# A change to a kernel

A Trainium2 kernel in Tile. Each change is traced through the code before it is run; then its result is given, and at the end why.

## The inputs

From the reference program:

~~~python
D_MODEL = 2048
BATCH = 1
SEQ = 256
DEPTH = 1
DEC_BATCH = 8
DEC_SEQ = 1
PAST_LEN = 2048
PAGE_SIZE = 128
RET_HEADS = 8
RET_QK_DIM = 128
RET_V_DIM = 256
RET_CHUNK = 128
ROPE_BASE = 10000.0
ATT_HEADS = 16
ATT_KV_HEADS = 4
HEAD_DIM = 128
GROUP = ATT_HEADS // ATT_KV_HEADS
IDX_HEADS = 16
IDX_DIM = 64
IDX_W_SCALE = (IDX_HEADS ** -0.5) * (IDX_DIM ** -0.5)
TOPK_MAX = 256
Q_BLOCK = 128
D_FF = 5632
EPS = 1e-6
RET_QK_W = RET_HEADS * RET_QK_DIM
RET_V_W = RET_HEADS * RET_V_DIM
ATT_Q_W = ATT_HEADS * HEAD_DIM
ATT_KV_W = ATT_KV_HEADS * HEAD_DIM
IDX_Q_W = IDX_HEADS * IDX_DIM
SPLITS = (RET_QK_W, RET_QK_W, RET_V_W, RET_V_W,
          ATT_Q_W, ATT_KV_W, ATT_KV_W,
          IDX_Q_W, IDX_DIM, IDX_HEADS,
          D_MODEL, D_MODEL)
IN_W = sum(SPLITS)
kernel_name = "retention_dsa_gated_macaron_step"
_take = jax.vmap(lambda a, i: a[i])
_drawn_inputs = setup_inputs
def setup_inputs(seed: int = 0) -> dict:
    key = jax.random.key(seed)
    ks = jax.random.split(key, 32)
    n_pages = PAST_LEN // PAGE_SIZE
    used = DEC_BATCH * n_pages
    n_phys = used + max(1, used // 4)
    nrm = lambda k, shape, scale: jax.random.normal(k, shape, jnp.float32) * scale
    gain = lambda k, n: 1.0 + 0.02 * jax.random.normal(k, (DEPTH, n), jnp.float32)
    page_table = jax.random.permutation(ks[0], n_phys)[:used].reshape(DEC_BATCH, n_pages).astype(jnp.int32)
    return {
        "x_prompt": nrm(ks[1], (BATCH, SEQ, D_MODEL), 1.0),
        "x_sample": nrm(ks[2], (DEC_BATCH, DEC_SEQ, D_MODEL), 1.0),
        "state_ret": nrm(ks[3], (DEPTH, DEC_BATCH, RET_HEADS, RET_QK_DIM, RET_V_DIM), 0.1),
        "cache_k": nrm(ks[4], (DEPTH, n_phys, PAGE_SIZE, ATT_KV_HEADS, HEAD_DIM), 1.0),
        "cache_v": nrm(ks[5], (DEPTH, n_phys, PAGE_SIZE, ATT_KV_HEADS, HEAD_DIM), 1.0),
        "cache_idx_k": nrm(ks[6], (DEPTH, n_phys, PAGE_SIZE, IDX_DIM), 1.0),
        "page_table": page_table,
        "ffn1_norm": gain(ks[7], D_MODEL),
        "ffn1_w1": nrm(ks[8], (DEPTH, D_MODEL, 2 * D_FF), D_MODEL ** -0.5),
        "ffn1_w2": nrm(ks[9], (DEPTH, D_FF, D_MODEL), D_FF ** -0.5),
        "mix_norm": gain(ks[10], D_MODEL),
        "w_in": nrm(ks[11], (DEPTH, D_MODEL, IN_W), D_MODEL ** -0.5),
        "q_norm": gain(ks[12], HEAD_DIM),
        "k_norm": gain(ks[13], HEAD_DIM),
        "ret_norm": gain(ks[14], RET_V_DIM),
        "w_ret_out": nrm(ks[15], (DEPTH, RET_V_W, D_MODEL), RET_V_W ** -0.5),
        "w_att_out": nrm(ks[16], (DEPTH, ATT_Q_W, D_MODEL), ATT_Q_W ** -0.5),
        "w_o": nrm(ks[17], (DEPTH, D_MODEL, D_MODEL), D_MODEL ** -0.5),
        "ffn2_norm": gain(ks[18], D_MODEL),
        "ffn2_w1": nrm(ks[19], (DEPTH, D_MODEL, 2 * D_FF), D_MODEL ** -0.5),
        "ffn2_w2": nrm(ks[20], (DEPTH, D_FF, D_MODEL), D_FF ** -0.5),
    }
def setup_inputs(seed=0):
    import zlib
    import numpy as np
    out = dict(_drawn_inputs(seed))
    spreads = {}
    factors = {'ffn1_norm': 4.031,
     'q_norm': 54.154,
     'k_norm': 7.496,
     'ret_norm': 40.842,
     'ffn2_norm': 7.493}
    for name, (base, spread) in spreads.items():
        noise = np.random.default_rng([zlib.crc32(name.encode()), seed]).standard_normal(out[name].shape)
        drawn = base * np.exp(spread * noise) if base else spread * noise
        out[name] = __import__('jax').numpy.asarray(drawn.astype(out[name].dtype))
    for name, factor in factors.items():
        out[name] = (out[name] * factor).astype(out[name].dtype)
    return out
~~~

## The kernel

This version passes the check below.

~~~python
from contextlib import ExitStack
import numpy as np
import concourse.bass as bass
import concourse.tile as tile
from concourse import mybir
from concourse._compat import with_exitstack
F32 = mybir.dt.float32
F32R = mybir.dt.float32r
I32 = mybir.dt.int32
U32 = mybir.dt.uint32
AF = mybir.ActivationFunctionType
ALU = mybir.AluOpType
AX = mybir.AxisListType
PSUM = bass.MemoryType.PSUM
DRAM = bass.MemoryType.DRAM
P = 128
D = 2048
KB = D // P
TP = 256
NB = 8
T = TP + NB
FF = 5632
FB = FF // P
CHUNKS = ((0, 16), (16, 32), (32, 44))
EPS = 1e-6
RH = 8
RV = 256
AH = 16
KVH = 4
IH = 16
ID = 64
PAST = 2048
PG = 128
NPG = PAST // PG
NEG = -3.0e38
BIG = -1.0e30
DEC_KEEP = 256
PRO_KEEP = 64
SCALE = float(128 ** -0.5)
OFF = dict(rq=0, rk=1024, rv=2048, rg=4096, aq=6144, ak=8192, av=8704, iq=9216, ik=10240, gr=10320, ga=12368)
ORDER = (("iq", 8), ("ak", 4), ("av", 4), ("aq", 16), ("rk", 8), ("rq", 8), ("rv", 16), ("gr", 16), ("rg", 16),
         ("ga", 16))
NQ = 24
AHEAD = 1500
BEHIND = 200
CC = {}
_c = 0
for _n, _w in (("ident", 128), ("cos", T), ("sin", T), ("causal", 384), ("kdec", 16), ("bm8", 8), ("rep", 128),
               ("pages", 16)):
    CC[_n] = (_c, _c + _w)
    _c += _w
CW = _c
GC = dict(g1=(0, 16), gm=(16, 32), g2=(32, 48), gq=(48, 49), gk=(49, 50), grn=(50, 52))
GW = 52
def log_decay():
    return np.log1p(-np.exp2(-5.0 - np.arange(RH, dtype=np.float32))).astype(np.float32)
def const_table():
    c = np.zeros((P, CW), np.float32)
    def put(n, a):
        s, e = CC[n]
        c[:a.shape[0], s:e] = a
    put("ident", np.eye(P, dtype=np.float32))
    half = 64
    inv = np.power(np.float32(10000.0), -np.arange(half, dtype=np.float32) / np.float32(half)).astype(np.float32)
    pos = np.concatenate([np.arange(TP), np.full(NB, PAST)]).astype(np.float32)
    ang = inv[:, None] * pos[None, :]
    put("cos", np.concatenate([np.cos(ang)] * 2, 0))
    put("sin", np.concatenate([np.sin(ang), -np.sin(ang)], 0))
    t = np.arange(P)
    s0 = np.where(t[None, :] <= t[:, None], 0.0, NEG)
    s1 = np.where(np.arange(TP)[None, :] <= t[:, None] + P, 0.0, NEG)
    put("causal", np.concatenate([s0, s1], 1))
    lg = log_decay()
    j = np.arange(TP, dtype=np.float32)
    kd = np.exp(lg[None, :] * (TP - 1.0 - j)[:, None])
    put("kdec", kd.reshape(2, P, RH).transpose(1, 0, 2).reshape(P, 16))
    bm = np.zeros((P, NB))
    bm[np.arange(P), np.arange(P) // IH] = 1.0 / 32.0
    put("bm8", bm)
    rep = np.zeros((P, P))
    for b in range(NB):
        rep[b, b * AH:(b + 1) * AH] = 1.0
    for h in range(IH):
        rep[64 + h, h::IH] = 1.0
    put("rep", rep)
    put("pages", np.tile(np.arange(16), (P, 1)))
    return c
def decay_table():
    lg = log_decay()
    i = np.arange(TP, dtype=np.float32)
    rel = i[None, :] - np.arange(P, dtype=np.float32)[:, None]
    m = np.where(rel >= 0, np.exp(lg[:, None, None] * np.maximum(rel, 0.0)[None]), 0.0)
    return m.astype(np.float32)
@with_exitstack
def layer(ctx: ExitStack, tc: tile.TileContext, xT, gains, consts, dmat, didx, pt, state, cidx, ck, cv,
          w1a, w2a, wik, win, wro, wao, wo, w1b, w2b,
          yT, o_st, o_k, o_v, o_ik, o_sts):
    nc = tc.nc
    lg = log_decay()
    g1 = [float(np.exp(v)) for v in lg]
    cpool = ctx.enter_context(tc.tile_pool(name="cpool", bufs=1))
    qpool = ctx.enter_context(tc.tile_pool(name="qpool", bufs=NQ))
    rawp = ctx.enter_context(tc.tile_pool(name="rawp", bufs=4))
    hip = ctx.enter_context(tc.tile_pool(name="hip", bufs=3))
    lop = ctx.enter_context(tc.tile_pool(name="lop", bufs=3))
    work = ctx.enter_context(tc.tile_pool(name="work", bufs=2))
    small = ctx.enter_context(tc.tile_pool(name="small", bufs=2))
    psm = ctx.enter_context(tc.tile_pool(name="psm", bufs=3, space=PSUM))
    psa = ctx.enter_context(tc.tile_pool(name="psa", bufs=4, space=PSUM))
    dpool = ctx.enter_context(tc.tile_pool(name="dpool", bufs=1, space=DRAM))
    cnt = [0]
    def nm(s):
        cnt[0] += 1
        return f"{s}_{cnt[0]}"
    def quad(dt=F32, shape=(P, 4, T), s="q"):
        return qpool.tile(list(shape), dt, tag="q", name=nm(s))
    def quads(n, dt=F32, s="q"):
        return [quad(dt, s=s) for _ in range(n)]
    def wt(s="w", shape=(P, T), dt=F32, tag="w", bufs=8):
        return work.tile(list(shape), dt, tag=tag, name=nm(s), bufs=bufs)
    def mt(s, shape=(P, 384), dt=F32):
        return work.tile(list(shape), dt, tag="m", name=nm(s), bufs=9)
    def st(shape, dt=F32, tag="s", bufs=4):
        return small.tile(list(shape), dt, tag=tag, name=nm(tag), bufs=bufs)
    def aux():
        return psa.tile([P, 512], F32, tag="aux", name=nm("aux"))
    class Blocks:
        def __init__(self, n, dt=F32, s="b"):
            self.n, self.dt, self.s, self.t = n, dt, s, {}
        def __getitem__(self, i):
            q = i // 4
            if q not in self.t:
                self.t[q] = quad(self.dt, s=self.s)
            return self.t[q][:, i % 4, :]
    G = cpool.tile([P, GW], F32, name="G")
    nc.scalar.dma_start(G, gains)
    X = Blocks(KB, s="x")
    for q in range(4):
        X[4 * q]
        nc.scalar.dma_start(X.t[q], xT[:, 4 * q:4 * q + 4, :])
    C = cpool.tile([P, CW], F32, name="C")
    nc.scalar.dma_start(C, consts)
    def cc(n):
        if n in GC:
            s, e = GC[n]
            return G[:, s:e]
        s, e = CC[n]
        return C[:, s:e]
    ident = cc("ident")
    onesD = cpool.tile([P, P], F32, name="onesD")
    nc.vector.memset(onesD, 1.0 / D)
    ones128 = cpool.tile([P, P], F32, name="ones128")
    nc.vector.memset(ones128, 1.0 / 128)
    ones256 = cpool.tile([P, P], F32, name="ones256")
    nc.vector.memset(ones256, 1.0 / 256)
    ones1 = cpool.tile([P, P], F32, name="ones1")
    nc.vector.memset(ones1, 1.0)
    epst = cpool.tile([P, 1], F32, name="epst")
    nc.vector.memset(epst, EPS)
    ptb = cpool.tile([P, NB, NPG], I32, name="ptb")
    nc.scalar.dma_start(ptb, bass.AP(tensor=pt.tensor, offset=pt.offset, ap=[[0, P], [NPG, NB], [1, NPG]]))
    ptf = cpool.tile([P, NB, NPG], F32, name="ptf")
    nc.vector.tensor_copy(ptf, ptb)
    did = cpool.tile([P, 1], F32, name="did")
    nc.scalar.dma_start(did, didx)
    kix = cpool.tile([P, 4, NPG], I32, name="kix")
    for s in range(2):
        r = slice(64 * s, 64 * s + 64)
        nc.vector.tensor_scalar(kix[r], ptf[r, s::2, :], 64.0, did[r], op0=ALU.mult, op1=ALU.add)
    xs = dpool.tile([P, KB, T], F32, name="xs")
    gs = dpool.tile([2, KB, P, T], F32, name="gs")
    ats = dpool.tile([P, AH, TP], F32, name="atsd")
    vs = dpool.tile([NB, RH * RV], F32, name="vs")
    def ahead():
        return tc.high_priority(offset=AHEAD)
    lo_turn = [0]
    lo_pool = [0]
    def mblock(src, nk, hi, lo, m=P):
        ps = psm.tile([P, 512], F32, tag="ps", name=nm("ps"))
        for c0 in range(0, nk, 8):
            n = min(8, nk - c0)
            wr = rawp.tile([P, 8, P], F32, tag="wr", name=nm("wr"))
            wh = hip.tile([P, 8, P], F32R, tag="wh", name=nm("wh"))
            wl = lop.tile([P, 8, P], F32R, tag="wl", name=nm("wl"))
            lo_turn[0] += 1
            eng = nc.gpsimd if lo_pool[0] and lo_turn[0] % lo_pool[0] == 0 else nc.vector
            with ahead():
                nc.sync.dma_start(wr[:, :n, :m], src[:, c0:c0 + n, :])
                nc.scalar.activation(wh[:, :n, :m], wr[:, :n, :m], AF.Copy)
                eng.tensor_sub(wl[:, :n, :m], wr[:, :n, :m], wh[:, :n, :m])
            for k in range(n):
                g = c0 + k
                nc.tensor.matmul(ps[:m, :T], wh[:, k, :m], hi[g], start=g == 0, stop=False)
                nc.tensor.matmul(ps[:m, :T], wh[:, k, :m], lo[g], start=False, stop=False)
                nc.tensor.matmul(ps[:m, :T], wl[:, k, :m], hi[g], start=False, stop=g == nk - 1)
        return ps[:m, :T]
    def newton(y, ms, t):
        nc.vector.tensor_tensor(t, y, y, op=ALU.mult)
        nc.vector.scalar_tensor_tensor(t, t, -0.5, ms, op0=ALU.mult, op1=ALU.mult)
        nc.vector.scalar_tensor_tensor(y, t, 1.5, y, op0=ALU.add, op1=ALU.mult)
    def newton_pool(y, ms, t):
        y3 = mt("y3", ms.shape)
        nc.scalar.activation(ms, ms, AF.Copy, scale=-0.5)
        nc.scalar.activation(y3, y, AF.Copy, scale=1.5)
        nc.gpsimd.tensor_mul(t, y, y)
        nc.gpsimd.tensor_mul(t, t, ms)
        nc.gpsimd.tensor_mul(t, t, y)
        nc.gpsimd.tensor_add(y, t, y3)
    def rsqrt(src, y, ms, t):
        nc.vector.tensor_scalar(ms, src, EPS, None, op0=ALU.add)
        nc.scalar.activation(t, ms, AF.Sqrt)
        nc.vector.reciprocal(y, t)
        newton(y, ms, t)
    class Norm:
        def __init__(self, gain):
            self.gain = cc(gain)
            self.hi = Blocks(KB, F32R, "hi")
            self.lo = Blocks(KB, F32R, "lo")
            self.acc = wt("acc", tag="acc", bufs=2)
        def add(self, k, x):
            g = self.gain[:, k:k + 1]
            nc.scalar.activation(self.hi[k], x, AF.Copy, scale=g)
            nc.vector.scalar_tensor_tensor(self.lo[k], x, g, self.hi[k], op0=ALU.mult, op1=ALU.subtract)
        def square(self, k, x):
            if k == 0:
                nc.scalar.activation(self.acc, x, AF.Square)
            else:
                sq = wt("sq")
                nc.scalar.activation(sq, x, AF.Square)
                nc.gpsimd.tensor_add(self.acc, self.acc, sq)
        def done(self):
            ps = aux()
            nc.tensor.matmul(ps[:, :T], onesD, self.acc, start=True, stop=True)
            ms, t = wt("ms"), wt("t")
            self.rstd = wt("rstd", tag="rstd", bufs=2)
            rsqrt(ps[:, :T], self.rstd, ms, t)
            return self.rstd
    def split(v, hi, lo):
        nc.scalar.activation(hi, v, AF.Copy)
        nc.vector.tensor_sub(lo, v, hi)
    def ffn(norm, w1, w2, out):
        for ci, (j0, j1) in enumerate(CHUNKS):
            n = j1 - j0
            hh, hl = Blocks(n, F32R, "hh"), Blocks(n, F32R, "hl")
            for j in range(j0, j1):
                pg = mblock(w1[2 * j], KB, norm.hi, norm.lo)
                if j == 0:
                    rstd = norm.done()
                g = wt("g")
                nc.vector.tensor_mul(g, pg, rstd)
                s = wt("s")
                nc.scalar.activation(s, g, AF.Silu)
                s2 = wt("s2")
                nc.gpsimd.tensor_mul(s2, s, rstd)
                pu = mblock(w1[2 * j + 1], KB, norm.hi, norm.lo)
                h = wt("h")
                nc.vector.tensor_mul(h, pu, s2)
                split(h, hh[j - j0], hl[j - j0])
            for m in range(KB):
                ps = mblock(w2[m][:, j0:j1, :], n, hh, hl)
                out(m, ps, ci == len(CHUNKS) - 1)
    norm = Norm("g1")
    for k in range(KB):
        norm.add(k, X[k])
    for k in range(KB):
        norm.square(k, X[k])
    mixn = Norm("gm")
    def out1(m, ps, last):
        with ahead():
            nc.vector.scalar_tensor_tensor(X[m], ps, 0.5, X[m], op0=ALU.mult, op1=ALU.add)
        if last:
            with ahead():
                mixn.add(m, X[m])
                mixn.square(m, X[m])
            if m % 4 == 3:
                nc.scalar.dma_start(xs[:, m - 3:m + 1, :], X.t[m // 4])
    ffn(norm, w1a, w2a, out1)
    lo_pool[0] = 2
    KT = [[quad(shape=(P, 1024 + h), s="kt") for h in range(2)] for _ in range(4)]
    kt_order = [(p, 8 * h + i) for h in range(2) for p in range(4) for i in range(8)]
    def load_kt(n):
        for _ in range(n):
            p, pg = kt_order.pop(0)
            o = (pg % 8) * PG
            nc.gpsimd.indirect_dma_start(out=KT[p][pg // 8][:, o:o + PG], out_offset=None, in_=cidx,
                                         in_offset=bass.IndirectOffsetOnAxis(ap=kix[:, p, pg:pg + 1], axis=0))
    def mixblock(src, m=P):
        return mblock(src, KB, mixn.hi, mixn.lo, m)
    blocks = {}
    b0 = 0
    for n, c in ORDER:
        for i in range(c):
            blocks[n, i] = win[b0]
            b0 += 1
    ps = mixblock(wik, 80)
    rstd = mixn.done()
    cosr = wt("cosr", tag="cosr", bufs=1)
    sinr = wt("sinr", tag="sinr", bufs=1)
    nc.gpsimd.tensor_mul(cosr, cc("cos"), rstd)
    nc.gpsimd.tensor_mul(sinr, cc("sin"), rstd)
    ik2 = wt("ik2", tag="ik2", bufs=1)
    nc.vector.tensor_mul(ik2[:64], ps[:64], rstd[:64])
    iw = wt("iw", tag="iw", bufs=1)
    nc.vector.tensor_mul(iw[64:80], ps[64:80], rstd[64:80])
    nc.scalar.activation(ik2[64:], ik2[:64], AF.Copy)
    nc.scalar.dma_start(o_ik, ik2[:64])
    IQ = Blocks(8, s="iq")
    for i in range(8):
        ps = mixblock(blocks["iq", i])
        nc.vector.tensor_mul(IQ[i], ps, rstd)
        load_kt(8)
    tasks, slow = [], []
    owed = [0.0, 0.0]
    def run_one(q):
        while q:
            try:
                with tc.high_priority(offset=-BEHIND):
                    next(q[0])
                return
            except StopIteration:
                q.pop(0)
    def step(n=1.0, m=0.0):
        for i, (q, r) in enumerate(((tasks, n), (slow, m))):
            owed[i] += r
            while owed[i] >= 1.0:
                owed[i] -= 1.0
                run_one(q)
    def drain(q):
        while q:
            run_one(q)
    pbias = wt("pbias", shape=(P, 384), tag="pbias", bufs=1)
    def prompt_index():
        pw = aux()
        wtok = st([P, 2, IH], tag="wtok", bufs=1)
        for tt in range(2):
            nc.tensor.transpose(pw[:, IH * tt:IH * tt + IH], iw[64:80, P * tt:P * tt + P], ident[64:80, 64:80])
        nc.vector.tensor_scalar(wtok.rearrange("p a b -> p (a b)"), pw[:, :2 * IH], 1.0 / 32.0, None, op0=ALU.mult)
        sc = mt("isc")
        cur = cc("causal")
        for h in range(IH):
            r = slice(64 * (h % 2), 64 * (h % 2) + 64)
            pi = aux()
            for tt, c0, n in ((0, 0, 128), (1, 128, 256)):
                nc.tensor.matmul(pi[:, c0:c0 + n], IQ[h // 2][r, P * tt:P * tt + P], ik2[r, :n], start=True, stop=True)
            rl = mt("rl")
            nc.scalar.activation(rl, pi[:, :384], AF.Relu)
            for tt, c0, n in ((0, 0, 128), (1, 128, 256)):
                nc.vector.scalar_tensor_tensor(sc[:, c0:c0 + n], rl[:, c0:c0 + n], wtok[:, tt, h:h + 1],
                                               cur[:, c0:c0 + n], op0=ALU.mult, op1=ALU.add)
            cur = sc
            yield
        wk = mt("iwk")
        for tt, c0, n in ((0, 0, 128), (1, 128, 256)):
            src = sc
            for r in range(PRO_KEEP // 8):
                m8 = st([P, 8], tag="m8")
                nc.vector.max(m8, src[:, c0:c0 + n])
                nc.vector.match_replace(out=wk[:, c0:c0 + n], in_to_replace=m8, in_values=src[:, c0:c0 + n],
                                        imm_value=NEG)
                src = wk
                if r % 4 == 3:
                    yield
        nc.vector.tensor_tensor(pbias, wk, sc, op=ALU.is_equal)
        nc.vector.tensor_scalar(pbias, pbias, NEG, None, op0=ALU.mult)
        yield
    dec = {}
    def decode_index():
        for p in range(4):
            for s in range(2):
                r = slice(64 * s, 64 * s + 64)
                nc.vector.tensor_copy(KT[p][1][r, 1024:1025], ik2[r, TP + 2 * p + s:TP + 2 * p + s + 1])
        qs = st([P, NB, IH], tag="qs", bufs=1)
        nc.vector.memset(qs, 0.0)
        for s in range(2):
            for par in range(2):
                for hq in range(2):
                    IQ[4 * hq]
                    src = IQ.t[hq][64 * par:64 * par + 64, :, TP + s::2].rearrange("p h b -> p b h")
                    nc.vector.tensor_copy(qs[64 * s:64 * s + 64, s::2, 8 * hq + par:8 * hq + 8:2], src)
        qz = st([P, 4, NB, IH], tag="qz", bufs=1)
        nc.vector.memset(qz, 0.0)
        for p in range(4):
            nc.vector.tensor_copy(qz[:, p, 2 * p:2 * p + 2, :], qs[:, 2 * p:2 * p + 2, :])
        pw = aux()
        nc.tensor.matmul(pw[:, :NB], cc("rep")[64:80], iw[64:80, TP:], start=True, stop=True)
        w8 = st([P, NB], tag="w8", bufs=1)
        nc.vector.tensor_mul(w8, pw[:, :NB], cc("bm8"))
        S8 = wt("S8", shape=(NB, PAST + 1), tag="S8", bufs=1)
        yield
        for c0, n in ((0, 512), (512, 512), (1024, 512), (1536, 513)):
            pi = aux()
            for a, w in (((0, min(n, 512)), (512, 1)) if n > 512 else ((0, n),)):
                if a == 512:
                    pi = aux()
                half, o = (0, c0) if c0 < 1024 else (1, c0 - 1024)
                for p in range(4):
                    nc.tensor.matmul(pi[:, :w], qz[:, p].rearrange("p b h -> p (b h)"),
                                     KT[p][half][:, o + a:o + a + w], start=p == 0, stop=p == 3)
                rl = mt("drl", (P, 512))
                nc.scalar.activation(rl[:, :w], pi[:, :w], AF.Relu)
                p8 = aux()
                nc.tensor.matmul(p8[:NB, :w], w8, rl[:, :w], start=True, stop=True)
                nc.scalar.activation(S8[:, c0 + a:c0 + a + w], p8[:NB, :w], AF.Copy)
                yield
        iu = st([NB, DEC_KEEP], U32, tag="iu", bufs=1)
        for r in range(DEC_KEEP // 8):
            m8 = st([NB, 8], tag="m88")
            nc.vector.max(m8, S8)
            nc.vector.max_index(iu[:, 8 * r:8 * r + 8], m8, S8)
            if r < DEC_KEEP // 8 - 1:
                nc.vector.match_replace(out=S8, in_to_replace=m8, in_values=S8, imm_value=NEG)
            yield
        uf = st([NB, DEC_KEEP], tag="uf", bufs=1)
        nc.vector.tensor_copy(uf, iu)
        b8 = st([NB, DEC_KEEP + 1], tag="b8", bufs=1)
        nc.vector.tensor_scalar(b8[:, :DEC_KEEP], uf, PAST - 0.5, BIG, op0=ALU.is_ge, op1=ALU.mult)
        mx = st([NB, 1], tag="mx8")
        nc.vector.tensor_reduce(mx, uf, axis=AX.X, op=ALU.max)
        nc.vector.tensor_scalar(b8[:, DEC_KEEP:], mx, PAST - 0.5, BIG, op0=ALU.is_lt, op1=ALU.mult)
        pb = aux()
        nc.tensor.matmul(pb[:, :DEC_KEEP + 1], cc("rep")[:NB], b8, start=True, stop=True)
        dbias = wt("dbias", tag="dbias", bufs=1)[:, :DEC_KEEP + 1]
        nc.scalar.activation(dbias, pb[:, :DEC_KEEP + 1], AF.Copy)
        pi = aux()
        for tt in range(2):
            nc.tensor.transpose(pi[:, NB * tt:NB * tt + NB], uf[:, P * tt:P * tt + P], ident[:NB, :NB])
        idc = st([P, 16], tag="idc", bufs=1)
        nc.vector.tensor_scalar(idc, pi[:, :16], PAST - 1.0, None, op0=ALU.min)
        ii = st([P, 16], I32, tag="ii", bufs=1)
        nc.vector.tensor_copy(ii, idc)
        nc.vector.tensor_single_scalar(ii, ii, 7, op=ALU.arith_shift_right)
        pgf = st([P, 16], tag="pgf", bufs=1)
        nc.vector.tensor_copy(pgf, ii)
        oh = st([P, 16, NPG], tag="oh", bufs=1)
        nc.vector.tensor_tensor(oh, cc("pages")[:, None, :].to_broadcast([P, 16, NPG]),
                                pgf[:, :, None].to_broadcast([P, 16, NPG]), op=ALU.is_equal)
        for tt in range(2):
            nc.vector.tensor_mul(oh[:, NB * tt:NB * tt + NB], oh[:, NB * tt:NB * tt + NB], ptf)
        ph = st([P, 16], tag="ph", bufs=1)
        nc.vector.tensor_reduce(ph, oh, axis=AX.X, op=ALU.add)
        nc.vector.tensor_sub(ph, ph, pgf)
        rowi = st([P, 16], I32, tag="rowi", bufs=1)
        nc.vector.scalar_tensor_tensor(rowi, ph, float(PG), idc, op0=ALU.mult, op1=ALU.add)
        dec.update(rowi=rowi, dbias=dbias)
        yield
    KN = Blocks(KVH, s="kn")
    VN = quad(shape=(P, 2, 512), s="vn")
    QN = Blocks(AH, s="qn")
    ATS = st([P, AH, NB], tag="ats", bufs=1)
    QS = st([P, AH, NB], tag="qsmp", bufs=1)
    KS = st([P, KVH, NB], tag="ksmp", bufs=1)
    VSELF = st([P, KVH, NB], tag="vself", bufs=1)
    def qknorm(raw, gain, mul):
        for i in (0, 2):
            ss, y, t = (mt(n, (P, 2, T)) for n in ("ss", "y", "t"))
            for j in range(2):
                sq = wt("sq")
                nc.scalar.activation(sq, raw[:, i + j, :], AF.Square)
                pq = aux()
                nc.tensor.matmul(pq[:, :T], ones128, sq, start=True, stop=True)
                nc.scalar.activation(ss[:, j, :], pq[:, :T], AF.Identity, bias=epst)
            nc.scalar.activation(t, ss, AF.Sqrt)
            nc.vector.reciprocal(y, t)
            newton_pool(y, ss, t)
            r = raw[:, i:i + 2, :]
            nc.vector.scalar_tensor_tensor(r, r, gain, y, op0=ALU.mult, op1=ALU.mult)
            if mul is not None:
                nc.vector.tensor_scalar(r, r, mul, None, op0=ALU.mult)
    def k_task():
        qknorm(KN.t[0], cc("gk"), None)
        nc.scalar.dma_start(o_k, KN.t[0])
        nc.vector.tensor_copy(KS, KN.t[0][:, :, TP:])
        yield
    def v_task(VT):
        nc.scalar.dma_start(o_v, VT)
        nc.vector.tensor_copy(VSELF, VT[:, :, TP:])
        for tt in range(2):
            pv = aux()
            for i in range(4):
                nc.tensor.transpose(pv[:, P * i:P * i + P], VT[:, i, P * tt:P * tt + P], ident)
            nc.scalar.activation(VN[:, tt, :], pv, AF.Copy)
        yield
    def q_task(g):
        qknorm(QN.t[g], cc("gq"), SCALE)
        nc.vector.tensor_copy(QS[:, 4 * g:4 * g + 4, :], QN.t[g][:, :, TP:])
        yield
    def prompt_attention(g):
        kn = KN[g]
        sm = {}
        mx = st([P, 8], tag="pmx")
        for i in range(4):
            h = 4 * g + i
            pa = aux()
            for tt, c0, n in ((0, 0, 128), (1, 128, 256)):
                nc.tensor.matmul(pa[:, c0:c0 + n], QN[h][:, P * tt:P * tt + P], kn[:, :n], start=True, stop=True)
            s = mt("psc")
            nc.vector.tensor_add(s, pa[:, :384], pbias)
            for tt, c0, n in ((0, 0, 128), (1, 128, 256)):
                nc.vector.tensor_reduce(mx[:, 2 * i + tt:2 * i + tt + 1], s[:, c0:c0 + n], axis=AX.X, op=ALU.max)
            sm[i] = s
            yield
        nm8 = st([P, 8], tag="pnm")
        nc.vector.tensor_scalar(nm8, mx, -1.0, None, op0=ALU.mult)
        sums = st([P, 8], tag="psum8")
        for i in range(4):
            for tt, c0, n in ((0, 0, 128), (1, 128, 256)):
                c = 2 * i + tt
                nc.scalar.activation(sm[i][:, c0:c0 + n], sm[i][:, c0:c0 + n], AF.Exp, bias=nm8[:, c:c + 1],
                                     accum_out=sums[:, c:c + 1])
        rc = st([P, 8], tag="prc")
        nc.vector.reciprocal(rc, sums)
        yield
        for i in range(4):
            h = 4 * g + i
            pp = sm[i]
            for tt, c0, n in ((0, 0, 128), (1, 128, 256)):
                c = 2 * i + tt
                nc.vector.tensor_scalar(pp[:, c0:c0 + n], pp[:, c0:c0 + n], rc[:, c:c + 1], None, op0=ALU.mult)
            pT = aux()
            for a in range(3):
                nc.tensor.transpose(pT[:, P * a:P * a + P], pp[:, P * a:P * a + P], ident)
            pts = mt("pts")
            nc.scalar.activation(pts, pT[:, :384], AF.Copy)
            po = aux()
            vsl = slice(P * g, P * g + P)
            nc.tensor.matmul(po[:, :P], VN[:, 0, vsl], pts[:, :P], start=True, stop=True)
            nc.tensor.matmul(po[:, P:TP], VN[:, 0, vsl], pts[:, P:2 * P], start=True, stop=False)
            nc.tensor.matmul(po[:, P:TP], VN[:, 1, vsl], pts[:, 2 * P:], start=False, stop=True)
            at = wt("att")
            nc.scalar.activation(at[:, :TP], po[:, :TP], AF.Copy)
            nc.scalar.dma_start(ats[:, h, :], at[:, :TP])
            yield
    def gather(src, b, s):
        t = quad(shape=(P, 2, 512), s=s)
        for tt in range(2):
            c = NB * tt + b
            nc.gpsimd.indirect_dma_start(out=t[:, tt, :], out_offset=None, in_=src,
                                         in_offset=bass.IndirectOffsetOnAxis(ap=dec["rowi"][:, c:c + 1], axis=0))
        return t
    def decode_attention():
        sT = psa.tile([P, 512], F32, tag="sT", name=nm("sT"), bufs=1)
        own = st([P, NB, KVH, 4], tag="own", bufs=1)
        for g in range(KVH):
            nc.vector.tensor_mul(own[:, :, g, :].rearrange("p b i -> p i b"), QS[:, 4 * g:4 * g + 4, :],
                                 KS[:, g:g + 1, :].to_broadcast([P, 4, NB]))
        yield
        for b in range(NB):
            kb = gather(ck, b, "kb")
            for tt in range(2):
                pk = aux()
                for g in range(KVH):
                    nc.tensor.transpose(pk[:, P * g:P * g + P], kb[:, tt, P * g:P * g + P], ident)
                kt = mt("dkt", (P, 512))
                nc.scalar.activation(kt, pk, AF.Copy)
                for g in range(KVH):
                    o = 128 * tt + 16 * b + 4 * g
                    nc.tensor.matmul(sT[:, o:o + 4], kt[:, P * g:P * g + P], QS[:, 4 * g:4 * g + 4, b],
                                     start=True, stop=True)
            yield
        sTs = mt("sTs", (P, TP))
        nc.scalar.activation(sTs, sT[:, :TP], AF.Copy)
        pd = aux()
        for tt in range(2):
            nc.tensor.transpose(pd[:, P * tt:P * tt + P], sTs[:, P * tt:P * tt + P], ident)
        nc.tensor.matmul(pd[:, TP:TP + 1], own.rearrange("p b g i -> p (b g i)"), ones1[:, :1], start=True, stop=True)
        sd = mt("sd", (P, DEC_KEEP + 1))
        nc.vector.tensor_add(sd, pd[:, :DEC_KEEP + 1], dec["dbias"])
        mx = st([P, 1], tag="dmx")
        nc.vector.tensor_reduce(mx, sd, axis=AX.X, op=ALU.max)
        nc.vector.tensor_scalar(mx, mx, -1.0, None, op0=ALU.mult)
        sm = st([P, 1], tag="dsm")
        nc.scalar.activation(sd, sd, AF.Exp, bias=mx, accum_out=sm)
        rc = st([P, 1], tag="drc")
        nc.vector.reciprocal(rc, sm)
        nc.vector.tensor_scalar(sd, sd, rc, None, op0=ALU.mult)
        pp = aux()
        for tt in range(2):
            nc.tensor.transpose(pp[:, P * tt:P * tt + P], sd[:, P * tt:P * tt + P], ident)
        pts = mt("dpt", (P, TP))
        nc.scalar.activation(pts, pp[:, :TP], AF.Copy)
        dg = mt("dg", (P, P))
        nc.vector.tensor_scalar(dg, ident, sd[:, DEC_KEEP:], None, op0=ALU.mult)
        pw = aux()
        nc.tensor.matmul(pw[:, :P], ones1, dg, start=True, stop=True)
        ow = mt("ow", (P, NB, KVH, 4))
        pw4 = pw[:, :P].rearrange("p (b g i) -> p b g i", b=NB, g=KVH)
        for g in range(KVH):
            nc.vector.tensor_mul(ow[:, :, g, :], pw4[:, :, g, :], VSELF[:, g, :, None].to_broadcast([P, NB, 4]))
        yield
        oT = psa.tile([P, 512], F32, tag="sT", name=nm("oT"), bufs=1)
        for b in range(NB):
            vb = gather(cv, b, "vb")
            for g in range(KVH):
                o = 16 * b + 4 * g
                for tt in range(2):
                    nc.tensor.matmul(oT[:, o:o + 4], vb[:, tt, P * g:P * g + P],
                                     pts[:, P * tt + o:P * tt + o + 4], start=tt == 0, stop=tt == 1)
            yield
        oT4 = oT[:, :P].rearrange("p (b g i) -> p g i b", b=NB, g=KVH)
        for g in range(KVH):
            nc.vector.tensor_add(ATS[:, 4 * g:4 * g + 4, :], oT4[:, g], ow[:, :, g, :].rearrange("p b i -> p i b"))
        yield
    tasks.append(prompt_index())
    slow.append(decode_index())
    for i in range(4):
        ps = mixblock(blocks["ak", i])
        nc.vector.tensor_mul(KN[i], ps, rstd)
        step(1, 1.5)
    tasks.insert(0, k_task())
    VT = quad(s="vt")
    for i in range(4):
        ps = mixblock(blocks["av", i])
        nc.vector.tensor_mul(VT[:, i, :], ps, rstd)
        step(2, 0.5)
    tasks.insert(0, v_task(VT))
    for i in range(AH):
        ps = mixblock(blocks["aq", i])
        nc.vector.tensor_mul(QN[i], ps, rstd)
        if i % 4 == 3:
            tasks.insert(0, q_task(i // 4))
        step(1.5, 0.5)
    drain(tasks)
    for g in range(KVH):
        tasks.append(prompt_attention(g))
    RK = Blocks(RH, s="rk")
    RQ = Blocks(RH, s="rq")
    def rotary(ps, out, mul):
        a, b = wt("ra"), wt("rb")
        nc.vector.scalar_tensor_tensor(a, ps, mul, cosr, op0=ALU.mult, op1=ALU.mult)
        nc.vector.scalar_tensor_tensor(b[:64], ps[64:], mul, sinr[64:], op0=ALU.mult, op1=ALU.mult)
        nc.vector.scalar_tensor_tensor(b[64:], ps[:64], mul, sinr[:64], op0=ALU.mult, op1=ALU.mult)
        nc.gpsimd.tensor_add(out, a, b)
    for i in range(RH):
        ps = mixblock(blocks["rk", i])
        rotary(ps, RK[i], SCALE)
        step(1, 0.5)
    for i in range(RH):
        ps = mixblock(blocks["rq", i])
        rotary(ps, RQ[i], 1.0)
        step(1, 0.5)
    VR = [quad(shape=(P, 2, 512), s="vr") for _ in range(4)]
    for i in range(16):
        ps = mixblock(blocks["rv", i])
        v = wt("rv")
        nc.vector.tensor_mul(v, ps, rstd)
        pv = aux()
        for tt in range(2):
            nc.tensor.transpose(pv[:, P * tt:P * tt + P], v[:, P * tt:P * tt + P], ident)
        nc.tensor.transpose(pv[:NB, TP:TP + P], v[:, TP:], ident)
        nc.scalar.activation(VR[i // 4][:, :, P * (i % 4):P * (i % 4) + P],
                             pv[:, :TP].rearrange("p (a b) -> p a b", a=2), AF.Copy)
        if i % 4 == 0:
            v8 = mt("v8", (NB, 512))
        nc.scalar.activation(v8[:, P * (i % 4):P * (i % 4) + P], pv[:NB, TP:TP + P], AF.Copy)
        if i % 4 == 3:
            nc.scalar.dma_start(vs[:, 512 * (i // 4):512 * (i // 4) + 512], v8)
        step(1.5, 0.5)
    drain(tasks)
    slow.append(decode_attention())
    RO = Blocks(16, s="ro")
    def retention_decode():
        po = psa.tile([P, RH, 2, NB], F32, tag="sT", name=nm("pod"), bufs=1)
        for b in range(NB):
            for hf in range(2):
                sb = quad(shape=(P, 4, RV), s="sb")
                nc.scalar.dma_start(sb, state[b, 4 * hf:4 * hf + 4].rearrange("h d e -> d h e"))
                vb = quad(shape=(P, 4, RV), s="vbc")
                nc.scalar.dma_start(vb.rearrange("p h e -> p (h e)"),
                                    vs[b:b + 1, 1024 * hf:1024 * hf + 1024].to_broadcast([P, 1024]))
                for i in range(4):
                    h = 4 * hf + i
                    kv = mt("kv", (P, RV))
                    nc.scalar.activation(kv, vb[:, i, :], AF.Copy, scale=RK[h][:, TP + b:TP + b + 1])
                    nc.vector.scalar_tensor_tensor(sb[:, i, :], sb[:, i, :], g1[h], kv, op0=ALU.mult, op1=ALU.add)
                    for e in range(2):
                        nc.tensor.matmul(po[:, h, e, b:b + 1], sb[:, i, P * e:P * e + P],
                                         RQ[h][:, TP + b:TP + b + 1], start=True, stop=True)
                nc.scalar.dma_start(o_sts[b, 4 * hf:4 * hf + 4].rearrange("h d e -> d h e"), sb)
                yield
        for h in range(RH):
            for e in range(2):
                nc.vector.tensor_copy(RO[2 * h + e][:, TP:], po[:, h, e, :])
        yield
    def retention_prompt():
        for h in range(RH):
            dm = mt("dm", (P, TP))
            nc.scalar.dma_start(dm, dmat[h])
            k, q = RK[h], RQ[h]
            v = VR[h // 2]
            o = RV * (h % 2)
            pk = aux()
            for tt in range(2):
                nc.tensor.transpose(pk[:, P * tt:P * tt + P], k[:, P * tt:P * tt + P], ident)
            kd = mt("kd", (P, TP))
            kdec = cc("kdec")
            for tt in range(2):
                nc.scalar.activation(kd[:, P * tt:P * tt + P], pk[:, P * tt:P * tt + P], AF.Copy,
                                     scale=kdec[:, 8 * tt + h:8 * tt + h + 1])
            p_s = aux()
            nc.tensor.matmul(p_s[:, :TP], k[:, :P], q[:, :TP], start=True, stop=True)
            nc.tensor.matmul(p_s[:, TP:TP + P], k[:, P:TP], q[:, P:TP], start=True, stop=True)
            ss = mt("rs")
            nc.vector.tensor_mul(ss[:, :TP], p_s[:, :TP], dm)
            nc.vector.tensor_mul(ss[:, TP:], p_s[:, TP:384], dm[:, :P])
            yield
            for e in range(2):
                po = aux()
                vo = slice(o + P * e, o + P * e + P)
                nc.tensor.matmul(po[:, :TP], v[:, 0, vo], ss[:, :TP], start=True, stop=False)
                nc.tensor.matmul(po[:, P:TP], v[:, 1, vo], ss[:, TP:], start=False, stop=True)
                nc.scalar.activation(RO[2 * h + e][:, :TP], po[:, :TP], AF.Copy)
            pst = aux()
            for tt in range(2):
                nc.tensor.matmul(pst[:, :RV], kd[:, P * tt:P * tt + P], v[:, tt, o:o + RV], start=tt == 0,
                                 stop=tt == 1)
            so = mt("so", (P, RV))
            nc.vector.tensor_copy(so, pst[:, :RV])
            nc.scalar.dma_start(o_st[h], so)
            yield
    def group_norm():
        for hq in range(4):
            ss, y, t = (mt(n, (P, 2, T)) for n in ("ss", "y", "t"))
            for i in range(2):
                h = 2 * hq + i
                pq = aux()
                for e in range(2):
                    sq = wt("sq")
                    nc.scalar.activation(sq, RO[2 * h + e], AF.Square)
                    nc.tensor.matmul(pq[:, :T], ones256, sq, start=e == 0, stop=e == 1)
                nc.scalar.activation(ss[:, i, :], pq[:, :T], AF.Identity, bias=epst)
            nc.scalar.activation(t, ss, AF.Sqrt)
            nc.vector.reciprocal(y, t)
            newton_pool(y, ss, t)
            for i in range(2):
                h = 2 * hq + i
                for e in range(2):
                    nc.vector.scalar_tensor_tensor(RO[2 * h + e], RO[2 * h + e], cc("grn")[:, e:e + 1], y[:, i, :],
                                                   op0=ALU.mult, op1=ALU.mult)
            yield
    tasks += [retention_prompt(), retention_decode(), group_norm()]
    def gate(i, n, which):
        ps = mixblock(blocks[n, i])
        g = wt("g")
        nc.vector.tensor_mul(g, ps, rstd)
        s = wt("s")
        nc.scalar.activation(s, g, AF.Sigmoid)
        nc.scalar.dma_start(gs[which, i], s)
    for i in range(16):
        gate(i, "gr", 0)
        step(2.5, 0.5)
    drain(tasks)
    RHI, RLO = Blocks(16, F32R, "rhi"), Blocks(16, F32R, "rlo")
    for i in range(16):
        ps = mixblock(blocks["rg", i])
        g = wt("g")
        nc.vector.tensor_mul(g, ps, rstd)
        s = wt("s")
        nc.scalar.activation(s, g, AF.Silu)
        r = wt("r")
        nc.gpsimd.tensor_mul(r, s, RO[i])
        split(r, RHI[i], RLO[i])
        step(0, 1.0)
    for i in range(16):
        gate(i, "ga", 1)
        step(0, 1.0)
    drain(slow)
    MG = Blocks(16, s="mg")
    AHI, ALO = Blocks(16, F32R, "ahi"), Blocks(16, F32R, "alo")
    MHI, MLO = Blocks(16, F32R, "mhi"), Blocks(16, F32R, "mlo")
    def sgate(which, i):
        t = wt("sg", tag="sg", bufs=3)
        nc.scalar.dma_start(t, gs[which, i])
        return t
    ATT = Blocks(16, s="att")
    for q in range(4):
        ATT[4 * q]
        nc.scalar.dma_start(ATT.t[q][:, :, :TP], ats[:, 4 * q:4 * q + 4, :])
        nc.gpsimd.tensor_copy(ATT.t[q][:, :, TP:], ATS[:, 4 * q:4 * q + 4, :])
    for m in range(KB):
        ps = mblock(wro[m], 16, RHI, RLO)
        nc.vector.tensor_mul(MG[m], ps, sgate(0, m))
        split(ATT[m], AHI[m], ALO[m])
    for m in range(KB):
        ps = mblock(wao[m], 16, AHI, ALO)
        t = wt("at")
        nc.vector.tensor_mul(t, ps, sgate(1, m))
        t2 = wt("at2")
        nc.gpsimd.tensor_add(t2, t, MG[m])
        split(t2, MHI[m], MLO[m])
    lo_pool[0] = 0
    X = Blocks(KB, s="x")
    for q in range(4):
        X[4 * q]
        nc.scalar.dma_start(X.t[q], xs[:, 4 * q:4 * q + 4, :])
    norm = Norm("g2")
    for m in range(KB):
        ps = mblock(wo[m], 16, MHI, MLO)
        nc.vector.tensor_add(X[m], ps, X[m])
        with ahead():
            norm.add(m, X[m])
            norm.square(m, X[m])
    def out2(m, ps, last):
        nc.vector.scalar_tensor_tensor(X[m], ps, 0.5, X[m], op0=ALU.mult, op1=ALU.add)
        if last:
            nc.scalar.dma_start(yT[:, m, :], X[m])
    ffn(norm, w1b, w2b, out2)
_OUTS = (((P, KB, T), "o_y"), ((RH, P, RV), "o_st"), ((P, KVH, T), "o_k"), ((P, KVH, T), "o_v"), ((ID, T), "o_ik"),
         ((NB, RH, P, RV), "o_sts"))
def _blocks(w):
    k, m = w.shape
    return np.ascontiguousarray(w.reshape(k // P, P, m // P, P).transpose(2, 1, 0, 3))
def _layout(inp):
    a = {n: np.asarray(v) for n, v in inp.items()}
    x = np.concatenate([a["x_prompt"][0], a["x_sample"][:, 0]], 0)
    r = {"xT": np.ascontiguousarray(x.reshape(T, KB, P).transpose(2, 1, 0))}
    c = np.zeros((P, GW), np.float32)
    for n, key, w in (("g1", "ffn1_norm", 16), ("gm", "mix_norm", 16), ("g2", "ffn2_norm", 16), ("gq", "q_norm", 1),
                      ("gk", "k_norm", 1), ("grn", "ret_norm", 2)):
        s, e = GC[n]
        c[:, s:e] = a[key][0].reshape(w, P).T
    r["gains"] = c
    r["consts"] = const_table()
    r["dmat"] = decay_table()
    r["didx"] = (np.arange(P) % 64).astype(np.float32)[:, None]
    r["pt"] = a["page_table"]
    r["state"] = a["state_ret"][0]
    r["cidx"] = np.ascontiguousarray(a["cache_idx_k"][0].transpose(0, 2, 1)).reshape(-1, PG)
    r["ck"] = a["cache_k"][0].reshape(-1, KVH * P)
    r["cv"] = a["cache_v"][0].reshape(-1, KVH * P)
    def w1(w):
        return np.ascontiguousarray(w.reshape(KB, P, 2, FB, P).transpose(3, 2, 1, 0, 4)).reshape(2 * FB, P, KB, P)
    r["w1a"] = w1(a["ffn1_w1"][0])
    r["w2a"] = _blocks(a["ffn1_w2"][0])
    w = a["w_in"][0]
    r["wik"] = np.ascontiguousarray(w[:, OFF["ik"]:OFF["ik"] + 80].reshape(KB, P, 80).transpose(1, 0, 2))
    r["win"] = np.concatenate([_blocks(w[:, OFF[n]:OFF[n] + P * k]) for n, k in ORDER], 0)
    r["wro"] = _blocks(a["w_ret_out"][0])
    r["wao"] = _blocks(a["w_att_out"][0])
    r["wo"] = _blocks(a["w_o"][0])
    r["w1b"] = w1(a["ffn2_w1"][0])
    r["w2b"] = _blocks(a["ffn2_w2"][0])
    return r
def kernel(**inputs):
    import concourse.bacc as bacc
    from concourse.bass_utils import run_bass_kernel_spmd
    arrays = {n: np.ascontiguousarray(v) for n, v in _layout(inputs).items()}
    nc = bacc.Bacc("TRN2", target_bir_lowering=False, num_devices=1)
    args = [nc.dram_tensor(n, v.shape, mybir.dt.from_np(v.dtype), kind="ExternalInput").ap()
            for n, v in arrays.items()]
    args += [nc.dram_tensor(n, s, F32, kind="ExternalOutput").ap() for s, n in _OUTS]
    with tile.TileContext(nc, schedule_with_timeline_sim=True) as tc:
        layer(tc, *args)
    o = run_bass_kernel_spmd(nc, [arrays], core_ids=[0]).results[0]
    y = o["o_y"].transpose(2, 1, 0).reshape(T, D)
    k = o["o_k"].transpose(2, 1, 0)
    v = o["o_v"].transpose(2, 1, 0)
    ik = o["o_ik"].T
    f = np.ascontiguousarray
    return (f(y[None, :TP]), f(y[TP:, None]), o["o_st"][None, None], f(k[None, None, :TP]), f(v[None, None, :TP]),
            f(ik[None, None, :TP]), o["o_sts"][None], f(k[None, TP:, None]), f(v[None, TP:, None]),
            f(ik[None, TP:, None]))
~~~

## The check

Each version is built for the chip and then run in the instruction-level simulator with its race detector on. The run must end, and the outputs must be finite and agree with the reference within bounds. A version can fail by a data race, a semaphore race, a deadlock, NaN or inf, wrong values, a read of memory that it has not written, or a refusal by the build. The simulator fills memory that was never written with NaN and refuses most reads of bytes that still belong to an earlier tile. Tile gives a tile its slot at its first write; tiles of one tag take their slots in the order in which the code first writes them, while other ready work may be reordered; a deadlock over slots is found when the kernel is built.

## Change 1, to the kernel above

~~~diff
--- before.py
+++ after.py
@@ -38,11 +38,11 @@
 PRO_KEEP = 64
 SCALE = float(128 ** -0.5)
 OFF = dict(rq=0, rk=1024, rv=2048, rg=4096, aq=6144, ak=8192, av=8704, iq=9216, ik=10240, gr=10320, ga=12368)
-ORDER = (("iq", 8), ("ak", 4), ("av", 4), ("aq", 16), ("rk", 8), ("rq", 8), ("rv", 16), ("gr", 16), ("rg", 16),
-         ("ga", 16))
+ORDER = (("iq", 8), ("ak", 4), ("av", 4), ("aq", 16), ("rk", 8), ("rq", 8), ("rv", 16), ("gr", 16), ("ga", 16),
+         ("rg", 16))
 NQ = 24
 AHEAD = 1500
-BEHIND = 200
+BEHIND = 60
 CC = {}
 _c = 0
 for _n, _w in (("ident", 128), ("cos", T), ("sin", T), ("causal", 384), ("kdec", 16), ("bm8", 8), ("rep", 128),
@@ -106,8 +106,9 @@
     work = ctx.enter_context(tc.tile_pool(name="work", bufs=2))
     small = ctx.enter_context(tc.tile_pool(name="small", bufs=2))
     psm = ctx.enter_context(tc.tile_pool(name="psm", bufs=3, space=PSUM))
-    psa = ctx.enter_context(tc.tile_pool(name="psa", bufs=4, space=PSUM))
+    psa = ctx.enter_context(tc.tile_pool(name="psa", bufs=3, space=PSUM))
     dpool = ctx.enter_context(tc.tile_pool(name="dpool", bufs=1, space=DRAM))
+    print("free", tile.free_sbuf_bytes_per_partition(tc))
     cnt = [0]
     def nm(s):
         cnt[0] += 1
@@ -124,6 +125,8 @@
         return small.tile(list(shape), dt, tag=tag, name=nm(tag), bufs=bufs)
     def aux():
         return psa.tile([P, 512], F32, tag="aux", name=nm("aux"))
+    def auxm():
+        return psa.tile([P, 512], F32, tag="auxm", name=nm("auxm"), bufs=1)
     class Blocks:
         def __init__(self, n, dt=F32, s="b"):
             self.n, self.dt, self.s, self.t = n, dt, s, {}
@@ -174,7 +177,7 @@
     def ahead():
         return tc.high_priority(offset=AHEAD)
     lo_turn = [0]
-    lo_pool = [0]
+    lo_pool = [()]
     def mblock(src, nk, hi, lo, m=P):
         ps = psm.tile([P, 512], F32, tag="ps", name=nm("ps"))
         for c0 in range(0, nk, 8):
@@ -183,7 +186,7 @@
             wh = hip.tile([P, 8, P], F32R, tag="wh", name=nm("wh"))
             wl = lop.tile([P, 8, P], F32R, tag="wl", name=nm("wl"))
             lo_turn[0] += 1
-            eng = nc.gpsimd if lo_pool[0] and lo_turn[0] % lo_pool[0] == 0 else nc.vector
+            eng = nc.gpsimd if lo_turn[0] % 4 in lo_pool[0] else nc.vector
             with ahead():
                 nc.sync.dma_start(wr[:, :n, :m], src[:, c0:c0 + n, :])
                 nc.scalar.activation(wh[:, :n, :m], wr[:, :n, :m], AF.Copy)
@@ -194,6 +197,9 @@
                 nc.tensor.matmul(ps[:m, :T], wh[:, k, :m], lo[g], start=False, stop=False)
                 nc.tensor.matmul(ps[:m, :T], wl[:, k, :m], hi[g], start=False, stop=g == nk - 1)
         return ps[:m, :T]
+    def root(ms, y, t):
+        nc.scalar.activation(t, ms, AF.Ln)
+        nc.scalar.activation(y, t, AF.Exp, scale=-0.5)
     def newton(y, ms, t):
         nc.vector.tensor_tensor(t, y, y, op=ALU.mult)
         nc.vector.scalar_tensor_tensor(t, t, -0.5, ms, op0=ALU.mult, op1=ALU.mult)
@@ -208,8 +214,7 @@
         nc.gpsimd.tensor_add(y, t, y3)
     def rsqrt(src, y, ms, t):
         nc.vector.tensor_scalar(ms, src, EPS, None, op0=ALU.add)
-        nc.scalar.activation(t, ms, AF.Sqrt)
-        nc.vector.reciprocal(y, t)
+        root(ms, y, t)
         newton(y, ms, t)
     class Norm:
         def __init__(self, gain):
@@ -229,7 +234,7 @@
                 nc.scalar.activation(sq, x, AF.Square)
                 nc.gpsimd.tensor_add(self.acc, self.acc, sq)
         def done(self):
-            ps = aux()
+            ps = auxm()
             nc.tensor.matmul(ps[:, :T], onesD, self.acc, start=True, stop=True)
             ms, t = wt("ms"), wt("t")
             self.rstd = wt("rstd", tag="rstd", bufs=2)
@@ -275,7 +280,6 @@
             if m % 4 == 3:
                 nc.scalar.dma_start(xs[:, m - 3:m + 1, :], X.t[m // 4])
     ffn(norm, w1a, w2a, out1)
-    lo_pool[0] = 2
     KT = [[quad(shape=(P, 1024 + h), s="kt") for h in range(2)] for _ in range(4)]
     kt_order = [(p, 8 * h + i) for h in range(2) for p in range(4) for i in range(8)]
     def load_kt(n):
@@ -308,13 +312,13 @@
     for i in range(8):
         ps = mixblock(blocks["iq", i])
         nc.vector.tensor_mul(IQ[i], ps, rstd)
-        load_kt(8)
+        load_kt(5)
     tasks, slow = [], []
     owed = [0.0, 0.0]
     def run_one(q):
         while q:
             try:
-                with tc.high_priority(offset=-BEHIND):
+                with tc.high_priority(offset=-BEHIND if q is tasks else -6 * BEHIND):
                     next(q[0])
                 return
             except StopIteration:
@@ -443,6 +447,8 @@
         nc.vector.scalar_tensor_tensor(rowi, ph, float(PG), idc, op0=ALU.mult, op1=ALU.add)
         dec.update(rowi=rowi, dbias=dbias)
         yield
+    gqs = st([P, 1], tag="gqs", bufs=1)
+    nc.vector.tensor_scalar(gqs, cc("gq"), SCALE, None, op0=ALU.mult)
     KN = Blocks(KVH, s="kn")
     VN = quad(shape=(P, 2, 512), s="vn")
     QN = Blocks(AH, s="qn")
@@ -450,7 +456,7 @@
     QS = st([P, AH, NB], tag="qsmp", bufs=1)
     KS = st([P, KVH, NB], tag="ksmp", bufs=1)
     VSELF = st([P, KVH, NB], tag="vself", bufs=1)
-    def qknorm(raw, gain, mul):
+    def qknorm(raw, gain):
         for i in (0, 2):
             ss, y, t = (mt(n, (P, 2, T)) for n in ("ss", "y", "t"))
             for j in range(2):
@@ -459,15 +465,12 @@
                 pq = aux()
                 nc.tensor.matmul(pq[:, :T], ones128, sq, start=True, stop=True)
                 nc.scalar.activation(ss[:, j, :], pq[:, :T], AF.Identity, bias=epst)
-            nc.scalar.activation(t, ss, AF.Sqrt)
-            nc.vector.reciprocal(y, t)
+            root(ss, y, t)
             newton_pool(y, ss, t)
             r = raw[:, i:i + 2, :]
             nc.vector.scalar_tensor_tensor(r, r, gain, y, op0=ALU.mult, op1=ALU.mult)
-            if mul is not None:
-                nc.vector.tensor_scalar(r, r, mul, None, op0=ALU.mult)
     def k_task():
-        qknorm(KN.t[0], cc("gk"), None)
+        qknorm(KN.t[0], cc("gk"))
         nc.scalar.dma_start(o_k, KN.t[0])
         nc.vector.tensor_copy(KS, KN.t[0][:, :, TP:])
         yield
@@ -481,7 +484,7 @@
             nc.scalar.activation(VN[:, tt, :], pv, AF.Copy)
         yield
     def q_task(g):
-        qknorm(QN.t[g], cc("gq"), SCALE)
+        qknorm(QN.t[g], gqs)
         nc.vector.tensor_copy(QS[:, 4 * g:4 * g + 4, :], QN.t[g][:, :, TP:])
         yield
     def prompt_attention(g):
@@ -605,13 +608,15 @@
     for i in range(4):
         ps = mixblock(blocks["ak", i])
         nc.vector.tensor_mul(KN[i], ps, rstd)
-        step(1, 1.5)
+        load_kt(6)
+        step(2, 1.0)
+    lo_pool[0] = (0, 1, 2)
     tasks.insert(0, k_task())
     VT = quad(s="vt")
     for i in range(4):
         ps = mixblock(blocks["av", i])
         nc.vector.tensor_mul(VT[:, i, :], ps, rstd)
-        step(2, 0.5)
+        step(3, 0.5)
     tasks.insert(0, v_task(VT))
     for i in range(AH):
         ps = mixblock(blocks["aq", i])
@@ -643,7 +648,7 @@
         ps = mixblock(blocks["rv", i])
         v = wt("rv")
         nc.vector.tensor_mul(v, ps, rstd)
-        pv = aux()
+        pv = auxm()
         for tt in range(2):
             nc.tensor.transpose(pv[:, P * tt:P * tt + P], v[:, P * tt:P * tt + P], ident)
         nc.tensor.transpose(pv[:NB, TP:TP + P], v[:, TP:], ident)
@@ -657,6 +662,7 @@
         step(1.5, 0.5)
     drain(tasks)
     slow.append(decode_attention())
+    lo_pool[0] = (0, 2)
     RO = Blocks(16, s="ro")
     def retention_decode():
         po = psa.tile([P, RH, 2, NB], F32, tag="sT", name=nm("pod"), bufs=1)
@@ -728,8 +734,7 @@
                     nc.scalar.activation(sq, RO[2 * h + e], AF.Square)
                     nc.tensor.matmul(pq[:, :T], ones256, sq, start=e == 0, stop=e == 1)
                 nc.scalar.activation(ss[:, i, :], pq[:, :T], AF.Identity, bias=epst)
-            nc.scalar.activation(t, ss, AF.Sqrt)
-            nc.vector.reciprocal(y, t)
+            root(ss, y, t)
             newton_pool(y, ss, t)
             for i in range(2):
                 h = 2 * hq + i
@@ -747,7 +752,10 @@
         nc.scalar.dma_start(gs[which, i], s)
     for i in range(16):
         gate(i, "gr", 0)
-        step(2.5, 0.5)
+        step(1.2, 0.5)
+    for i in range(16):
+        gate(i, "ga", 1)
+        step(1.2, 1.0)
     drain(tasks)
     RHI, RLO = Blocks(16, F32R, "rhi"), Blocks(16, F32R, "rlo")
     for i in range(16):
@@ -759,10 +767,7 @@
         r = wt("r")
         nc.gpsimd.tensor_mul(r, s, RO[i])
         split(r, RHI[i], RLO[i])
-        step(0, 1.0)
-    for i in range(16):
-        gate(i, "ga", 1)
-        step(0, 1.0)
+        step(0, 1.5)
     drain(slow)
     MG = Blocks(16, s="mg")
     AHI, ALO = Blocks(16, F32R, "ahi"), Blocks(16, F32R, "alo")
@@ -787,7 +792,7 @@
         t2 = wt("at2")
         nc.gpsimd.tensor_add(t2, t, MG[m])
         split(t2, MHI[m], MLO[m])
-    lo_pool[0] = 0
+    lo_pool[0] = ()
     X = Blocks(KB, s="x")
     for q in range(4):
         X[4 * q]
~~~

### Trace

1. The diff, in order.
- `ORDER` swaps `ga` and `rg`; `BEHIND` 200 to 60.
- `psa` default bufs 4 to 3, a `print("free", ...)`, and a new PSUM tag `auxm` with one slot.
- `lo_pool` becomes a tuple tested against `lo_turn[0] % 4`; it is set after `ak`, after `rv`, and before the second X.
- `root` (Ln, then Exp with scale -0.5) replaces Sqrt and reciprocal in `rsqrt`, `qknorm` and `group_norm`.
- `Norm.done` and the `rv` transposes use `auxm`.
- `load_kt(8)` becomes 5 in the `iq` loop plus 6 in the `ak` loop.
- The slow queue runs at `-6 * BEHIND`.
- `gqs` (tag `gqs`, [128,1]) replaces the separate SCALE multiply.
- Step rates change in `ak`, `av`, `gr`, `ga`, `rg`; the `ga` loop moves before `drain(tasks)`.

2. `ORDER`: do host and device still agree? `_layout` concatenates `win` over `ORDER`, and `blocks[n, i] = win[b0]` walks the same tuple. Both follow the swap.

3. PSUM banks: `ps` 3, `aux` 3, `auxm` 1, `sT` 1 give 8, and the limit is 8 banks of 2 KiB per partition. Does three `aux` slots suffice? `prompt_attention` holds `pT` and then `po`; `decode_index` holds `pi` and `p8`; each is copied out by ScalarE or VectorE. No segment keeps three across a yield. In `rv`, `auxm` is read by two activations before the next trip writes it, so one slot serialises without a cycle.

4. Low-part subtraction on GpSimd: `eng.tensor_sub(wl, wr, wh)` touches only SBUF, which that engine may access. `()` makes the membership test false, so the first ffn stays on VectorE. Legal.

5. `root`: `t = Ln(ms)`, `y = Exp(-0.5 t)`, and the inputs carry EPS, so they are positive. In `newton_pool`, `ms` is scaled in place only after `root` has read it. The Newton step refines table error as before. `gqs` is written by `tensor_scalar` from `cc("gq")` before `q_task` reads it; gain times SCALE is applied once. Values stand.

6. `load_kt`: 8 x 5 = 40 and 4 x 6 = 24 make 64, the length of `kt_order`. Are reads ahead of loads? After 40, half 0 is complete for all p, and half 1 for p=0. The slow queue takes one segment per `ak` trip: the preamble at i=0, c0=0 at i=1, c0=512 at i=2, c0=1024 at i=3. In trip 3 `load_kt(6)` reaches 64 before `step`, so the first read of half 1 follows every load. Column 1024 is written in the preamble. Closed.

7. Slots of tag `q` (24). Before `aq`: mixn 8, KT 8, IQ 2 and KN make 19. KT's last reads are slow segments 5 and 6, run in `av`, so QN's four fit. Later: mixn 8, RK 2, RQ 2, VR 4, RO 4 is 20; `sb` and `vbc` make 22 and one gather 23. It fits by count.

8. Tag `sT`, one slot, is used by `sT` and `oT` in `decode_attention` and by `po` (`pod`) in `retention_decode`, both live across yields. Can the two now overlap? Count the segments.
Slow queue: `ak` 4, `av` 2, `aq` 8, `rk` 4, `rq` 4, `rv` 8 is 30. `decode_index` yields 1 + 5 + 32 + 1 = 39 times. `gr` at 0.5 adds 8, giving 38. `ga` i=0 is segment 39. At `ga` i=1 the generator ends and `decode_attention` runs its `own` segment. At `ga` i=2, b=0 first writes `sT`, and i=9 is b=7.

9. Task queue at 1.2 a trip: `retention_prompt` takes 16 yields, `retention_decode` 17, `group_norm` 4. `retention_decode` occupies steps 17 to 33. Step 17 falls in trip 15 (1.2 x 15 = 18), which is `gr` i=14, so `pod` is first written there. Step 33, with `tensor_copy(RO[2 * h + e][:, TP:], po[:, h, e, :])`, falls in trip 28 (33.6), which is `ga` i=11. Floating-point rounding may shift a step by one trip, no more.
Thus code order is: `pod` first write at `gr` 14, `sT` first write at `ga` 2, last `pod` read at `ga` 11. In the earlier version `gr` ran tasks at 2.5 and drained them, and the slow queue had only reached the `own` segment by then, so no overlap existed.

10. Is an overlap by itself fatal? `sT`'s first matmul must wait until `pod` is released. The remaining `retention_decode` work does not read `sT`, and other ready work may be reordered, so the scheduler could run it first. Something else must tie the two together. Look at tag `m`, nine slots, given in the order in which the code first writes them.

11. Each decode b makes two `kt = mt("dkt", (P, 512))`. A `kt` is released only after its four matmuls `nc.tensor.matmul(sT[:, o:o + 4], kt[...], ...)`, which cannot run until `pod` is released. Each `retention_decode` segment needs four `kv = mt("kv", (P, RV))` from the same tag.
Run it: after `ga` i=2, 2 slots are stuck on `kt`; i=3, 4; i=4, 6; i=5, 8. At i=6 (b=4) the ninth `kt` takes the last slot and the tenth has none.
The `kv` tiles of earlier segments were written and freed in between.

12. Does `retention_decode` finish before that? At `ga` i=6 (trip 23, 27.6) task step 27 has run, its segment 11 of 17. Segments 12 to 16 still each write four `kv` tiles, and segment 17 holds the final copies of `po`. These `kv` tiles follow the tenth `kt` in code order. So the tenth `kt` waits for a `kt` slot, the older `kt` tiles wait for the `sT` matmuls, `sT` waits for `pod`, `pod` waits for segments 12 to 17, and those wait for `kv` slots behind the tenth `kt`. A closed cycle. Lowering the priority of the slow queue does not break it, since first writes within tag `m` keep code order. A shift of one trip leaves at least four segments behind.

13. Remaining places: `gs[1, i]` is written earlier in code and read in `sgate` later, tracked by the DRAM tile. `rg` reads RO after `drain(tasks)`. `free_sbuf_bytes_per_partition` is not printed, so nothing rests on it.

14. Weighing: arithmetic, new operands and load order all close. The interleaving of `decode_attention` with `retention_decode`, through one `sT` slot and nine `m` slots, gives a cycle independent of schedule, which slot allocation should meet during the build. The forecast is a deadlock.

Verdict before the run: it deadlocks (chance of passing: 5 in 100).

### Result

The version deadlocked.

~~~text
DeadlockException: Deadlock detected!
Tile sg_2849_19124 (needed by I-19125, InstDMACopy from kernel.py::777) is waiting for a slot of tag 'sg' of pool 'work' (bufs=3); all of that tag's slots are held by sg_2823_18924, sg_2833_18992, sg_2841_19058.
Tile sT_2349_16002 (needed by I-16113, InstMatmult from kernel.py::560) is waiting for a slot of tag 'sT' of pool 'psa' (bufs=1); all of that tag's slots are held by pod_2278_15645.
Tile dkt_2456_16627 (needed by I-16628, InstActivation from kernel.py::557) is waiting for a slot of tag 'm' of pool 'work' (bufs=9); all of that tag's slots are held by dkt_2368_16111, dkt_2370_16122, dkt_2388_16231, dkt_2390_16242, dkt_2414_16376, dkt_2416_16387, dkt_2434_16496, dkt_2436_16507, dkt_2454_16616.
Tile aux_2493_16851 (needed by I-16852, InstMatmult from kernel.py::555) is waiting for a slot of tag 'aux' of pool 'psa' (bufs=3); all of that tag's slots are held by aux_2455_16622, aux_2473_16731, aux_2475_16742.
Tile vbc_2513_16966 (needed by I-16967, InstDMACopy from kernel.py::674) is waiting for a slot of tag 'q' of pool 'qpool' (bufs=24); all of that tag's slots are held by hi_1079_8082, hi_1112_8303, hi_1146_8526, hi_1180_8749, kb_2492_16844, lo_1080_8084, lo_1113_8305, lo_1147_8528, lo_1181_8751, rk_1639_11796, rk_1687_12102, ro_2084_14548, ro_2141_14877, ro_2189_15140, ro_2236_15399, rq_1741_12437, rq_1791_12751, sb_2466_16699, sb_2486_16819, sb_2506_16939, sb_2512_16964, vbc_2467_16701, vbc_2487_16821, vbc_2507_16941.
Tile ps_2640_17689 (needed by I-17696, InstMatmult from kernel.py::196) is waiting for a slot of tag 'ps' of pool 'psm' (bufs=3); all of that tag's slots are held by ps_2580_17350, ps_2600_17463, ps_2630_17608.
Tile wr_2679_17978 (needed by I-17981, InstDMACopy from kernel.py::191) is waiting for a slot of tag 'wr' of pool 'rawp' (bufs=4); all of that tag's slots are held by wr_2657_17806, wr_2666_17875, wr_2669_17905, wr_2676_17948.
[cut]
~~~

## Trying a fix

Steps 8 to 12 found it: `sT_2349` waits for `pod_2278`, and the nine `dkt` tiles hold all of tag `m`. `pod` needs a slot that `decode_attention` does not use. The eight banks are taken, but the one `auxm` slot is idle from `rv` until the last `Norm.done`.

~~~diff
--- before.py
+++ after.py
@@ -666,5 +666,5 @@
     RO = Blocks(16, s="ro")
     def retention_decode():
-        po = psa.tile([P, RH, 2, NB], F32, tag="sT", name=nm("pod"), bufs=1)
+        po = psa.tile([P, RH, 2, NB], F32, tag="auxm", name=nm("pod"), bufs=1)
         for b in range(NB):
             for hf in range(2):
~~~

`sT` no longer waits for `pod`, so each `kt` leaves tag `m` after its own four matmuls and the `kv` tiles follow. PSUM stays at eight banks. The `rv` readers precede `pod`, and `drain(tasks)` precedes the next `auxm` user. Tag `q` peaks near 20 + 2 + 1 = 23 of 24. A later slot cycle or a wrong value that the deadlock hid remains the risk, and looks small. Chance of passing: 88 in 100.

The patched version passed the check.

The run confirms that a slot apart from `sT` for `pod` ends the deadlock; the patched version was not run on a chip. The patch cures the fault and keeps the overlap and every hunk; only `auxm` is shared further. "Tag `q` peaks near 20 + 2 + 1 = 23" counts `VR` too long: `retention_prompt`, its last reader, ends at task step 16, so code order gives 16 + 2 + 1 = 19 while `sb`, `vbc` and a gather are in use. Nor is that the peak of the kernel: at the end of the `wro` loop `RHI`, `RLO`, `MG`, `AHI` and `ALO` hold 4 tiles each and `ATT` one, 21 in code order, as they do in the kernel before the change.

## Why change 1 failed

The deciding rule is the check's statement that a tile takes its slot at its first write, in code order within a tag. The kernel before the change ran `drain(tasks)` after `gr`, before any `sT` matmul, so `pod` had been released and no `dkt` could pile up. That the later `kv` tiles close the cycle follows from the code; no printed line of the message names one.

On a chip. The build stops while the instructions are being ordered, so no program exists and nothing reaches a chip.

The trace in hindsight. Steps 8 to 12 decided it and hold: the yield count, the overlap of `pod` with `sT`, and the tenth `kt` in nine slots. Recounts agree: 30 slow segments by the end of `rv`, 38 after `gr`, and task step 33 at trip 28. The result alone does not settle step 10's question. The sum in step 7 keeps `VR` beside `sb` and `vbc`, though its last read comes before `retention_decode` starts; the verdict does not rest on it. The patched version keeps the new `root`, `load_kt` counts and GpSimd subtraction, which supports steps 4 to 6 in the simulator, though no run tested those hunks alone.

To carry over. When loops that advance interleaved generators are reordered or given new step rates, recount which trip first writes and last reads each one-slot tile, then count how many tiles of other shared tags pile up behind the waiting one.
